# A change to a kernel

A Trainium2 kernel in Tile for eight cores. Each change is traced through the code before it is run; then its result is given, and at the end why.

## The inputs

From the reference program:

~~~python
D_MODEL = 1024
BATCH = 1
SEQ = 512
DEPTH = 1
D_MIX = D_MODEL
D_ATTN = D_MIX // 2
D_POOL = D_MIX - D_ATTN
HEAD_DIM = 64
ATTN_HEADS = D_ATTN // HEAD_DIM
DILATED_PATTERNS = ((128, 1), (512, 4), (2048, 16))
WBLK = 128
POOL_WINDOWS = (2, 4, 8, 16)
N_POOL_GROUPS = len(POOL_WINDOWS)
POOL_GROUP_DIM = D_POOL // N_POOL_GROUPS
PEER_HEADS = 8
N_KEYS = 128
N_EXPERTS = N_KEYS * N_KEYS
PEER_TOPK = 16
PEER_QDIM = 256
PEER_HALF = PEER_QDIM // 2
TOKEN_CHUNK = 128
EPS = 1e-6
NEG = -1e30
kernel_name = "hymba_dilated_pool_peer_block"
_drawn_inputs = setup_float32
def setup_float32(seed: int = 0) -> dict:
    key = jax.random.key(0)
    ks = jax.random.split(key, 13)
    f32 = jnp.float32
    x = jax.random.normal(ks[0], (BATCH, SEQ, D_MODEL), f32)
    norm_mix = 1.0 + 0.1 * jax.random.normal(ks[1], (DEPTH, D_MODEL), f32)
    w_in = jax.random.normal(ks[2], (DEPTH, D_MODEL, 3 * D_ATTN + D_POOL), f32) * D_MODEL ** -0.5
    w_pool = jax.random.normal(ks[3], (DEPTH, N_POOL_GROUPS, POOL_GROUP_DIM, POOL_GROUP_DIM), f32) * POOL_GROUP_DIM ** -0.5
    pool_scale = 1.0 + 0.1 * jax.random.normal(ks[4], (DEPTH, D_POOL), f32)
    w_out = jax.random.normal(ks[5], (DEPTH, D_MIX, D_MODEL), f32) * D_MIX ** -0.5
    norm_ffn = 1.0 + 0.1 * jax.random.normal(ks[6], (DEPTH, D_MODEL), f32)
    w_query = jax.random.normal(ks[7], (DEPTH, D_MODEL, PEER_HEADS * PEER_QDIM), f32) * D_MODEL ** -0.5
    sub_keys = jax.random.normal(ks[8], (DEPTH, PEER_HEADS, 2, N_KEYS, PEER_HALF), f32) * PEER_HALF ** -0.5
    expert_u = jax.random.normal(ks[9], (DEPTH, N_EXPERTS, D_MODEL), f32) * D_MODEL ** -0.5
    expert_v = jax.random.normal(ks[10], (DEPTH, N_EXPERTS, D_MODEL), f32) * PEER_TOPK ** -0.5
    norm_final = 1.0 + 0.1 * jax.random.normal(ks[11], (D_MODEL,), f32)
    return {"x": x, "norm_mix": norm_mix, "w_in": w_in, "w_pool": w_pool, "pool_scale": pool_scale,
            "w_out": w_out, "norm_ffn": norm_ffn, "w_query": w_query, "sub_keys": sub_keys,
            "expert_u": expert_u, "expert_v": expert_v, "norm_final": norm_final}
def setup_float32(seed=0):
    import zlib
    import numpy as np
    out = dict(_drawn_inputs(seed))
    spreads = {}
    factors = {}
    for name, (base, spread) in spreads.items():
        noise = np.random.default_rng([zlib.crc32(name.encode()), seed]).standard_normal(out[name].shape)
        drawn = base * np.exp(spread * noise) if base else spread * noise
        out[name] = __import__('jax').numpy.asarray(drawn.astype(out[name].dtype))
    for name, factor in factors.items():
        out[name] = (out[name] * factor).astype(out[name].dtype)
    return out
def setup_inputs():
    return {k: jnp.asarray(v).astype(jnp.bfloat16) for k, v in setup_float32(0).items()}
~~~

## The kernel

This version passes the check below.

~~~python
import numpy as np
import ml_dtypes
from concourse import mybir, bass
BF = mybir.dt.bfloat16
F32 = mybir.dt.float32
I32 = mybir.dt.int32
ALU = mybir.AluOpType
ACTF = mybir.ActivationFunctionType
RSQRT = ACTF.Abs_reciprocal_sqrt
AX = mybir.AxisListType
ALL = ("core_a", "core_b", "hbm")
NEG = -1e30
EPS = 1e-6
bf = ml_dtypes.bfloat16
def input_shard_spec():
    return {
        "expert_u": (None, ALL, None),
        "expert_v": (None, ALL, None),
        "w_query": (None, None, ALL),
        "sub_keys": (None, ALL, None, None, None),
    }
def _consts():
    q = np.arange(128)[:, None]
    k = np.arange(128)[None, :]
    def lnc(off):
        d = q - k + 128 * off
        c = ((d >= 0) & (d <= 128)).astype(int) + ((d >= 0) & (d % 4 == 0)) + ((d >= 0) & (d % 16 == 0))
        m = np.where(c > 0, np.log(np.maximum(c, 1)), NEG).astype(np.float32)
        hi = m.astype(bf)
        lo = np.where(c > 0, m - hi.astype(np.float32), 0.0).astype(bf)
        return hi, lo
    m0, m1, m2 = lnc(0), lnc(1), lnc(2)
    mask = np.concatenate([np.concatenate([m2[x], m1[x], m0[x]], 1) for x in range(2)], 1)
    p = np.arange(128)
    sel = (p[:, None] % 16 == np.arange(16)[None, :]).astype(np.float32)
    pat = np.concatenate([(p[:, None] // 8) == (p[None, :] // 8), (p[:, None] // 4) == (p[None, 0:64] // 4)], 1) / 1024.0
    code = np.broadcast_to(np.array([a * 16 + b for a, b in _cand()], np.float32), (128, 50))
    cb = np.concatenate([sel.astype(bf), pat.astype(bf), code.astype(bf)], 1)
    bands = np.zeros((8, 128, 288), np.float32)
    inv = np.zeros((8, 64, 129), np.float32)
    for c in range(8):
        w = (2, 4, 8, 16)[c // 2]
        s = np.arange(128)[:, None]
        t = np.arange(128)[None, :]
        band = ((t - s >= 0) & (t - s < w)).astype(np.float32)
        eye = np.eye(128)
        bands[c, :, 0:128] = band - eye * np.minimum(t + 1, w)
        bands[c, :, 128:256] = band - eye * w
        bands[c, :, 256:272] = (t + 128 - s < w)[:, 0:16]
        bands[c, :, 272:288] = p[:, None] == 16 * c + np.arange(16)[None, :]
        inv[c, :, 0:128] = 1.0 / np.minimum(np.arange(128) + 1, w)
        inv[c, :, 128] = 1.0 / w
    return mask.astype(bf), cb, bands.astype(bf), inv
def _cand():
    out = [(0, b) for b in range(16)]
    out += [(a, 0) for a in range(1, 16)]
    out += [(1, b) for b in range(1, 8)]
    out += [(2, b) for b in range(1, 5)]
    out += [(3, b) for b in range(1, 4)]
    out += [(4, b) for b in range(1, 3)]
    out += [(a, 1) for a in range(5, 8)]
    return out
def kernel(tc, ins, outs):
    nc = tc.nc
    V, S, P, T = nc.vector, nc.scalar, nc.gpsimd, nc.tensor
    G8 = [list(range(8))]
    mask_n, cb_n, bands_n, inv_n = _consts()
    mask_d = nc.inline_tensor(mask_n, name="c_mask")
    cb_d = nc.inline_tensor(cb_n, name="c_bf")
    bands_d = nc.inline_tensor(bands_n, name="c_band")
    inv_d = nc.inline_tensor(inv_n, name="c_inv")
    SYNC = mybir.DependencyInfo(mybir.DependencyClass.Sync, mybir.DependencyReason.DATA)
    stream = []
    def paced(depth, **kw):
        d = nc.sync.dma_start(**kw)
        if len(stream) >= depth:
            tc.add_manual_dep(d.ins, stream[-depth].ins.name, SYNC, reason="pace the weight stream")
        stream.append(d)
        return d
    ET = mybir.EngineType
    with tc.sbuf_pool(name="sb", bufs=1) as sb, tc.psum_pool(name="ps", bufs=1) as ps, \
            tc.manual_schedule(engines={ET.PE, ET.Activation, ET.DVE, ET.Pool, ET.SP}):
        def bank(dt, n, name, tag="b", bufs=5):
            return ps.tile([128, n], dt, name=name, tag=tag, bufs=bufs)
        def after(d, instr):
            tc.add_manual_dep(d.ins, instr.ins.name, SYNC, reason="hold the weight stream")
        x = sb.tile([128, 4, 1024], BF, name="x", tag="t8", bufs=3)
        xv = ins["x"][0].rearrange("(a p) d -> p a d", p=128)
        ident_t = sb.tile([128, 128], BF, name="ident")
        ident = ident_t[:]
        vec = sb.tile([20, 128], BF, name="vec")
        nc.sync.dma_start(out=x[:, 0, :], in_=xv[:, 0, :])
        nc.sync.dma_start(out=x[:, 1, :], in_=xv[:, 1, :])
        nc.scalar.dma_start(out=vec[0:8], in_=ins["norm_mix"][0].rearrange("(a p) -> a p", p=128))
        nc.sync.dma_start(out=x[:, 2, :], in_=xv[:, 2, :])
        pid = nc.sync.partition_id()
        win = sb.tile([128, 8, 4, 64], BF, name="win", tag="s4")
        wv = ins["w_in"][0].rearrange("(a p) (k c) -> p a k c", p=128, k=4)
        for k in range(4):
            if k == 2:
                nc.sync.dma_start(out=x[:, 3, :], in_=xv[:, 3, :])
            nc.sync.dma_start(out=win[:, :, k, :], in_=wv[:, :, k, bass.ds(pid * 64, 64)])
        mask_t = sb.tile([128, 768], BF, name="mask")
        nc.sync.dma_start(out=mask_t[:], in_=mask_d[:, :])
        mask = mask_t[:]
        bands = sb.tile([128, 288], BF, name="bands", tag="bands", bufs=1)
        inv = sb.tile([128, 129], F32, name="inv", tag="inv", bufs=1)
        epst = sb.tile([128, 1], F32, name="epst")
        V.memset(epst[:], EPS)
        diagc = sb.tile([128, 128], I32, name="diagc")
        P.iota(diagc[:], pattern=[[1, 128]], base=0, channel_multiplier=-1)
        dummy = sb.tile([128, 1], F32, name="dummy")
        def preload(func):
            S.activation(out=dummy[:], in_=epst[:], func=func)
        preload(RSQRT)
        wrm = sb.tile([128, 512], BF, name="wrm")
        V.memset(wrm[:], 0.0)
        V.tensor_scalar(ident, diagc[:], 0, None, op0=ALU.is_equal)
        def stir(n):
            pw = bank(F32, 512, "pw")
            for _ in range(n):
                T.matmul(pw[:], wrm[:, 0:128], wrm[:], start=True, stop=True)
        stir(5)
        onesf_t = sb.tile([128, 128], F32, name="onesf")
        V.memset(onesf_t[:], 1.0)
        onesf = onesf_t[:]
        onesb_t = sb.tile([128, 128], BF, name="onesb")
        V.memset(onesb_t[:], 1.0)
        onesb = onesb_t[:]
        qsc = sb.tile([128, 1], F32, name="qsc")
        V.memset(qsc[0:64], 0.125)
        V.memset(qsc[64:128], 1.0)
        kz = sb.tile([128, 512], BF, name="kz", tag="kz", bufs=1)
        V.memset(kz[64:128], 0.0)
        wpool = sb.tile([128, 4, 2, 128], BF, name="wpool", tag="wpool", bufs=1)
        smalls = [(vec[8:16], ins["norm_ffn"][0].rearrange("(a p) -> a p", p=128)),
                  (vec[16:20], ins["pool_scale"][0].rearrange("(a p) -> a p", p=128)),
                  (bands[:], bands_d[bass.ds(pid, 1), :, :].rearrange("o p f -> (o p) f")),
                  (inv[64:128], inv_d[bass.ds(pid, 1), :, :].rearrange("o p f -> (o p) f"))]
        big = []
        wo = []
        for c in range(2):
            w = sb.tile([128, 4, 1024], BF, name="w4", tag="w4", bufs=4)
            for g in range(2):
                r = c * 512 + g * 256
                big.append((w[:, 2 * g:2 * g + 2], ins["w_out"][0, r:r + 256].rearrange("(h p) d -> p h d", p=128)))
            wo += [w[:, r, :] for r in range(4)]
        woa, wop = wo[0:4], wo[4:8]
        big.insert(2, (wpool[64:128], ins["w_pool"][0].rearrange("g (h p) d -> p g h d", h=2)))
        dg = sb.tile([128, 4, 128], F32, name="dg", tag="un", bufs=3)
        u0 = sb.tile([128, 2, 1024], BF, name="un", tag="un", bufs=3)
        big.insert(3, (u0[:], ins["expert_u"][0].rearrange("(a p) c -> p a c", p=128)[:, 0:2, :]))
        for n, (o, i) in enumerate(big):
            paced(3, out=o, in_=i)
            for o, i in smalls[2 * n:2 * n + 2]:
                nc.sync.dma_start(out=o, in_=i)
        vecT = sb.tile([128, 20], BF, name="vecT")
        gmix, gffn, pscale = vecT[:, 0:8], vecT[:, 8:16], vecT[:, 16:20]
        ss = sb.tile([128, 4], F32, name="ss")
        rstd = sb.tile([128, 4], F32, name="rstd")
        xT = sb.tile([128, 8, 512], BF, name="xT", tag="t8", bufs=3)
        winb = sb.tile([128, 8, 256], BF, name="winb", tag="g4", bufs=4)
        def fold(E, k):
            E.tensor_tensor(winb[:, :, k * 64:(k + 1) * 64], win[:, :, k, :],
                            gexp[:], op=ALU.mult)
        def root(a0, a1):
            S.activation(out=rstd[:, a0:a1], in_=ss[:, a0:a1], func=RSQRT, scale=1.0 / 1024, bias=epst[:])
        prb = [bank(F32, 256, "prb") for _ in range(2)]
        def diag(a):
            S.mul(dg[:, a, :], ident, rstd[:, a:a + 1])
        def rowscale(a):
            T.matmul(prb[a // 2][:, a % 2 * 128:a % 2 * 128 + 128], onesf, dg[:, a, :], start=True, stop=True)
        def square(a):
            sq = sb.tile([128, 1024], BF, name="sq", tag="s2", bufs=4)
            S.activation(out=sq[:], in_=x[:, a, :], func=ACTF.Square, accum_out=ss[:, a:a + 1])
        pvec = ps.tile([128, 20], BF, name="pvec", tag="f", bufs=1)
        T.transpose(pvec[:, 0:8], vec[0:8], ident[0:8, 0:8])
        V.tensor_copy(gmix, pvec[:, 0:8])
        gexp = sb.tile([128, 8, 64], BF, name="gexp", tag="s2", bufs=4)
        V.tensor_copy(gexp[:], gmix.unsqueeze(2).to_broadcast([128, 8, 64]))
        def tokens(a):
            pt = ps.tile([128, 8, 128], BF, name="pt", tag="t", bufs=2)
            for k in range(8):
                T.transpose(pt[:, k, :], x[:, a, k * 128:(k + 1) * 128], ident)
            V.tensor_copy(xT[:, :, a * 128:(a + 1) * 128], pt[:])
        for a in range(3):
            tokens(a)
            square(a)
            if a == 1:
                fold(V, 0)
                root(0, 2)
                diag(0)
                diag(1)
        fold(V, 1)
        rowscale(0)
        rowscale(1)
        square(3)
        root(2, 4)
        diag(2)
        tokens(3)
        V.tensor_scalar(dg[:, 3, :], ident, rstd[:, 3:4], None, op0=ALU.mult)
        fold(V, 2)
        fold(V, 3)
        P.memset(wpool[0:64], 0.0)
        pqk = bank(F32, 512, "pqk")
        def qk(c, k0, k1):
            for k in range(k0, k1):
                T.matmul(pqk[:, c], winb[:, k, 0:128], xT[:, k, c], start=(k == 0), stop=(k == 7))
        rb = sb.tile([128, 512], F32, name="rb", tag="s2", bufs=4)
        c3, c4 = slice(0, 384), slice(384, 512)
        qk(c3, 0, 8)
        qk(c4, 0, 3)
        S.copy(rb[:, 0:256], prb[0][:])
        rowscale(2)
        rowscale(3)
        S.copy(rb[:, 256:512], prb[1][:])
        qk(c4, 3, 8)
        qT = sb.tile([128, 512], BF, name="qT", tag="qT", bufs=1)
        preload(ACTF.Exp)
        for c in (slice(0, 256), slice(256, 512)):
            V.scalar_tensor_tensor(kz[0:64, c], pqk[64:128, c], 1.0, rb[64:128, c], op0=ALU.mult, op1=ALU.mult)
        for c in (slice(384, 512), slice(0, 384)):
            V.scalar_tensor_tensor(qT[:, c], pqk[:, c], qsc[:], rb[:, c], op0=ALU.mult, op1=ALU.mult)
        ORD = (3, 2, 1, 0)
        psc, mx, den, pe, pn, ptp, pT = [[None] * 4 for _ in range(7)]
        prob = sb.tile([128, 8, 512], BF, name="prob", tag="t8", bufs=3)
        def masks(a):
            n = (a + 1) * 128
            psc[a] = bank(F32, 512, "psc")
            m = min(n, 384)
            for x in range(2):
                T.matmul(psc[a][:, n - m:n], ident, mask[:, x * 384 + 384 - m:x * 384 + 384], start=(x == 0), stop=False)
                if a == 3:
                    T.matmul(psc[a][:, 0:128], ident, mask[:, x * 384:x * 384 + 128], start=False, stop=False)
        def score(a):
            n = (a + 1) * 128
            T.matmul(psc[a][:, 0:n], qT[:, a * 128:(a + 1) * 128], kz[:, 0:n], start=False, stop=True)
        def peak(a):
            n = (a + 1) * 128
            mx[a] = sb.tile([128, 1], F32, name="mx", bufs=4)
            V.tensor_reduce(mx[a][:], psc[a][:, 0:n], axis=AX.X, op=ALU.max, negate=True)
        def expo(a):
            n = (a + 1) * 128
            pe[a] = prob[:, a]
            den[a] = sb.tile([128, 1], F32, name="den", bufs=4)
            S.activation(out=pe[a][:, 0:n], in_=psc[a][:, 0:n], func=ACTF.Exp, bias=mx[a][:], accum_out=den[a][:])
        msend = sb.tile([128, 8, 4, 16], BF, name="msend")
        po = [None] * 4
        sends = []
        def norm(a):
            n = (a + 1) * 128
            pn[a] = prob[:, 4 + a]
            V.reciprocal(den[a][:], den[a][:])
            d = V.tensor_scalar(pn[a][:, 0:n], pe[a][:, 0:n], den[a][:], None, op0=ALU.mult)
            return d
        def spread(a):
            ptp[a] = ps.tile([128, 4, 128], BF, name="ptp", tag="t", bufs=2)
            for b in range(a + 1):
                T.transpose(ptp[a][:, b, :], pn[a][:, b * 128:(b + 1) * 128], ident)
        def flip(a):
            pT[a] = prob[:, a].rearrange("p (b q) -> p b q", b=4)
            V.tensor_copy(pT[a][:, 0:a + 1, :], ptp[a][:, 0:a + 1, :])
        def windows(pwin, a0, a1):
            if a0 == 0:
                T.matmul(pwin[:, 0, :], vz[:, 0, :], bands[:, 0:128], start=True, stop=True)
            for a in range(max(a0, 1), a1):
                T.matmul(pwin[:, a, :], vz[:, a, :], bands[:, 128:256], start=True, stop=False)
                T.matmul(pwin[:, a, 0:16], vz[:, a - 1, :], bands[:, 256:272], start=False, stop=True)
        def window123(pwin):
            S.mul(msend[64:128, :, 1:4, :].rearrange("p s a j -> p a s j"),
                  pwin[64:128, 1:4, :].rearrange("p a (s j) -> p a s j", j=16), inv[64:128, 128:129])
        def window0(pwin):
            sends.append(V.tensor_tensor(msend[64:128, :, 0, :], pwin[64:128, 0, :].rearrange("p (s j) -> p s j", j=16),
                                         inv[64:128, 0:128].rearrange("p (s j) -> p s j", j=16), op=ALU.mult))
        def attend(a):
            if a % 2:
                po[a] = bank(F32, 256, "po")
            p_ = po[a | 1][:, a % 2 * 128:a % 2 * 128 + 128]
            for b in range(a + 1):
                T.matmul(p_, vz[:, b, :], pT[a][:, b, :], start=(b == 0), stop=(b == a))
            if a % 2 == 0:
                sends.append(S.copy(msend[0:64, :, a:a + 2, :].rearrange("p s a j -> p a s j"),
                                    po[a | 1][0:64, :].rearrange("p (a s j) -> p a s j", a=2, j=16)))
        vz = sb.tile([128, 4, 128], BF, name="vz")
        pvz = [ps.tile([128, 2, 128], F32, name="pvz", tag="f", bufs=1), None]
        def values(a):
            for k in range(8):
                T.matmul(pvz[a // 2][:, a % 2, :], xT[:, k, a * 128:(a + 1) * 128], winb[:, k, 128:256],
                         start=(k == 0), stop=(k == 7))
        def scale_values(a):
            S.mul(vz[:, a, :], pvz[a // 2][:, a % 2, :], rstd[:, a:a + 1])
        masks(3)
        masks(2)
        masks(1)
        pvz[1] = ps.tile([128, 2, 128], F32, name="pvz2", tag="b", bufs=5)
        score(3)
        peak(3)
        expo(3)
        masks(0)
        score(2)
        peak(2)
        expo(2)
        score(1)
        peak(1)
        expo(1)
        score(0)
        values(0)
        values(1)
        scale_values(0)
        scale_values(1)
        values(2)
        norm(3)
        peak(0)
        expo(0)
        norm(2)
        spread(3)
        values(3)
        scale_values(2)
        scale_values(3)
        flip(3)
        spread(2)
        norm(1)
        flip(2)
        norm(0)
        pwin = ps.tile([128, 4, 128], F32, name="pwin", tag="f", bufs=1)
        windows(pwin, 0, 2)
        spread(1)
        windows(pwin, 2, 4)
        window123(pwin)
        flip(1)
        spread(0)
        attend(3)
        flip(0)
        attend(2)
        attend(1)
        window0(pwin)
        attend(0)
        uv = ins["expert_u"][0].rearrange("(a p) c -> p a c", p=128)
        vv = ins["expert_v"][0].rearrange("(a p) c -> p a c", p=128)
        un = []
        def load_u(g, dep=None, depth=2):
            u = sb.tile([128, 2, 1024], BF, name="un", tag="un", bufs=3)
            d = paced(depth, out=u[:], in_=uv[:, 2 * g:2 * g + 2, :])
            if dep is not None:
                after(d, dep)
            un.append(u)
        un.append(u0)
        u1 = sb.tile([128, 2, 1024], BF, name="un", tag="un", bufs=3)
        un.append(u1)
        paced(3, out=u1[:, 0, 0:512], in_=uv[:, 2, 0:512])
        after(paced(3, out=u1[:, 0, 512:1024], in_=uv[:, 2, 512:1024]), sends[-1])
        paced(5, out=u1[:, 1], in_=uv[:, 3, :])
        keys = sb.tile([128, 2, 128], BF, name="keys")
        wq = sb.tile([128, 8, 256], BF, name="wq")
        paced(4, out=wq[:], in_=ins["w_query"][0].rearrange("(a p) c -> p a c", p=128))
        u34 = sb.tile([128, 4, 1024], BF, name="u34", tag="t8", bufs=3)
        ud = []
        def load_ud(g, u=None, dep=None, depth=2):
            if u is None:
                u = sb.tile([128, 2, 1024], BF, name="ud", tag="un", bufs=3)[:]
            for q in range(4):
                kw = dict(out=u[32 * q:32 * q + 32].rearrange("p a (e c) -> p (a e) c", e=4),
                          in_=ins["expert_u"][0][g * 256:(g + 1) * 256, q * 256:(q + 1) * 256].rearrange("(a p) c -> p a c", p=32))
                if q == 0:
                    d = paced(depth, **kw)
                    if dep is not None:
                        after(d, dep)
                else:
                    d = nc.sync.dma_start(**kw)
                    if q == 3:
                        stream[-1] = d
            ud.append(u)
            return d
        load_u(2, None, 3)
        identf = sb.tile([128, 128], F32, name="identf")
        P.tensor_copy(identf[:], ident)
        mrecv = sb.tile([128, 8, 64], BF, name="mrecv")
        pieces = ((0, 2, 1), (2, 4, 15), (4, 8, 18))
        halls = [sb.tile([128, 8, b - a, 64], BF, name=f"hall{a}") for a, b, _ in pieces]
        def hall(k, n=1):
            i = min(k // 2, 2)
            return halls[i][:, :, k - 2 * i:k - 2 * i + n, :]
        lrecv = sb.tile([128, 192], BF, name="lrecv")
        gx = [sb.tile([128, 8, 16, 16], BF, name=f"gx{t}") for t in range(4)]
        yrecv = [sb.tile([128, 8, 128], BF, name=f"yr{t}") for t in range(3)]
        ylast = [sb.tile([128, 768 if h == 0 else 256], BF, name=f"yl{h}") for h in range(2)]
        frecv = [sb.tile([128, 8, 128], BF, name=f"fr{t}") for t in range(3)]
        fr3 = sb.tile([64, 8, 256], BF, name="fr3")
        frecv += [fr3[0:32], fr3[32:64]]
        shared = [mrecv[:], lrecv[:]] + [h[:] for h in halls] + [g[:] for g in gx] + [y[:] for y in yrecv + ylast] + [f[:] for f in frecv]
        with tc.collective(replica_groups=G8, shared_outs=shared, sems=19) as cc:
            cc.remote_dma_broadcast_einops(mrecv[:], msend[:].rearrange("p s t j -> p s (t j)"),
                                           remote_sem=cc.sems[0], rearrange="R p S f -> S p R f")
            cc.wait_inc(cc.sems[0], 16, acquire=[mrecv[:]])
            iotab = sb.tile([128, 128, 16], BF, name="iotab")
            P.iota(iotab[:], pattern=[[1, 128], [0, 16]], base=0, channel_multiplier=0, allow_small_or_imprecise_dtypes=True)
            iota16 = sb.tile([128, 16, 16], BF, name="iota16")
            P.iota(iota16[:], pattern=[[1, 16], [0, 16]], base=0, channel_multiplier=0, allow_small_or_imprecise_dtypes=True)
            uT = sb.tile([128, 16, 8, 128], BF, name="uT")
            def flop_u(e, tag="t"):
                pu = ps.tile([128, 8, 128], BF, name="pu", tag=tag, bufs=2 if tag == "t" else 5)
                for k in range(8):
                    T.transpose(pu[:, k, :], un[e // 2][:, e % 2, k * 128:(k + 1) * 128], ident)
                return pu
            def keep_u(e, pu, E):
                (V.tensor_copy if E is V else S.copy)(uT[:, e], pu[:])
            def prep_u(e, E, tag="t"):
                keep_u(e, flop_u(e, tag), E)
            pv2 = ps.tile([128, 20], BF, name="pv2", tag="t", bufs=2)
            T.transpose(pv2[:], vec[:], ident[0:20, 0:20])
            V.tensor_copy(vecT[:, 8:20], pv2[:, 8:20])
            pxo = ps.tile([128, 8, 64], F32, name="pxo", tag="t", bufs=2)
            for k in range(8):
                for a in range(4):
                    T.matmul(pxo[:, k, a * 16:(a + 1) * 16], x[:, a, k * 128:(k + 1) * 128], bands[:, 272:288], start=True, stop=True)
            xoT = sb.tile([128, 8, 64], BF, name="xoT")
            V.tensor_copy(xoT[:], pxo[:])
            groups = ((0, 4), (4, 7), (7, 8))
            preload(RSQRT)
            px2s = [bank(F32, 64 * (k1 - k0), "px2") for k0, k1 in groups]
            prep_u(0, S)
            pmx = bank(F32, 256, "pmx")
            for g in range(4):
                for h in range(2):
                    T.matmul(pmx[:, g * 64:(g + 1) * 64], wpool[:, g, h, :], mrecv[:, 2 * g + h, :],
                             start=(h == 0), stop=(h == 1))
            mpair = sb.tile([128, 4, 64], BF, name="mpair")
            mr = mrecv[0:64].rearrange("p (g h) t -> p g h t", h=2)
            for h in range(2):
                V.tensor_copy(mpair[64 * h:64 * h + 64], mr[:, :, h, :])
            mixT = sb.tile([128, 4, 64], BF, name="mixT")
            V.tensor_tensor(mixT[:], pmx[:].rearrange("p (g t) -> p g t", g=4),
                            pscale.unsqueeze(2).to_broadcast([128, 4, 64]), op=ALU.mult)
            x2T = sb.tile([128, 8, 64], F32, name="x2T")
            sqT = sb.tile([128, 8, 64], BF, name="sqT")
            x2g = sb.tile([128, 8, 64], F32, name="x2g", tag="s2", bufs=4)
            def px2(k):
                g = 0 if k < 4 else 1 if k < 7 else 2
                return px2s[g][:, (k - groups[g][0]) * 64:(k - groups[g][0] + 1) * 64]
            def proj_a(k):
                for r in range(4):
                    T.matmul(px2(k), woa[r][:, k * 128:(k + 1) * 128], mpair[:, r, :], start=(r == 0 and k < 4), stop=False)
            def proj_p(k):
                for g in range(4):
                    T.matmul(px2(k), wop[g][:, k * 128:(k + 1) * 128], mixT[:, g, :], start=False,
                             stop=(g == 3 and k not in (4, 5)))
            def sums(g):
                ks = slice(*groups[g])
                v = px2s[g][:].rearrange("p (k t) -> p k t", t=64)
                if g == 0:
                    V.tensor_tensor(x2T[:, ks], v, xoT[:, ks], op=ALU.add)
                    v = x2T[:, ks]
                S.activation(out=sqT[:, ks], in_=v, func=ACTF.Square)
                V.tensor_tensor(x2g[:, ks], v, gffn[:, ks].unsqueeze(2).to_broadcast([128, groups[g][1] - groups[g][0], 64]), op=ALU.mult)
            def keep_sums(g):
                V.tensor_copy(x2T[:, slice(*groups[g])], px2s[g][:].rearrange("p (k t) -> p k t", t=64))
            proj_a(0)
            for g in (1, 2):
                T.matmul(px2s[g][:], ident, xoT[:, groups[g][0]:groups[g][1], :], start=True, stop=False)
            for k in (4, 5, 6, 7):
                proj_a(k)
            proj_p(0)
            proj_p(4)
            for k in (1, 2, 3):
                proj_a(k)
                proj_p(k)
            for k in (5, 6, 7):
                proj_p(k)
            sums(0)
            sums(1)
            sums(2)
            pu1 = flop_u(1)
            pss = bank(F32, 64, "pss")
            for k in range(8):
                T.matmul(pss[:], onesb, sqT[:, k, :], start=(k == 0), stop=(k == 7))
            r2 = sb.tile([128, 64], F32, name="r2")
            S.activation(out=r2[:], in_=pss[:], func=RSQRT, scale=1.0 / 1024, bias=epst[:])
            hfT = sb.tile([128, 8, 64], BF, name="hfT", tag="qT", bufs=1)
            for (k0, k1, sem), hp in zip(pieces, halls):
                h_done = V.tensor_tensor(hfT[:, k0:k1], x2g[:, k0:k1], r2[:].unsqueeze(1).to_broadcast([128, k1 - k0, 64]), op=ALU.mult)
                cc.remote_dma_broadcast_einops(hp[:].rearrange("p r k t -> p r (k t)"),
                                               hfT[:, k0:k1].rearrange("p k t -> p (k t)"),
                                               remote_sem=cc.sems[sem], repeat="R p f -> S p R f")
                cc.wait_inc(cc.sems[sem], 16, acquire=[hp[:]])
            keep_u(1, pu1, V)
            prep_u(2, S)
            prep_u(3, V, "b")
            def flip_u(e):
                V.transpose(out=uT[:, e].rearrange("p k (a c) -> p a k c", a=4),
                            in_=ud[e // 2 - 3][:, e % 2].rearrange("p (a k c) -> p a k c", a=4, k=8))
            sc = sb.tile([128, 4, 2, 128], I32, name="sc", tag="s4")
            keep_sums(1)
            keep_sums(2)
            prep_u(4, S, "b")
            prep_u(5, V)
            preload(ACTF.Gelu)
            load_ud(3, u34[:, 0:2, :], h_done, 3)
            load_ud(4, u34[:, 2:4, :], None, 3)
            paced(2, out=keys[:], in_=ins["sub_keys"][0, 0].rearrange("p k c -> k p c"))
            load_ud(5, depth=4)
            cb = sb.tile([128, 258], BF, name="cb")
            paced(3, out=cb[:], in_=cb_d[:, :])
            keyc_t = sb.tile([128, 128], I32, name="keyc")
            P.iota(keyc_t[:], pattern=[[1, 128]], base=0, channel_multiplier=0)
            keyc = keyc_t[:]
            code_t = sb.tile([128, 50], I32, name="code")
            P.tensor_copy(code_t[:], cb[:, 208:258])
            code = code_t[:]
            pat_t = sb.tile([128, 192], F32, name="pat")
            P.tensor_copy(pat_t[:], cb[:, 16:208])
            pat = [pat_t[:, 0:128], pat_t[0:64, 128:192]]
            sel_t = sb.tile([128, 4, 16, 4], BF, name="sel")
            P.memset(sel_t[:], 0.0)
            for kk in range(4):
                P.tensor_copy(sel_t[:, kk, :, kk], cb[:, 0:16])
            sel = sel_t[:].rearrange("p a j k -> p a (j k)")
            qr = sb.tile([128, 2, 4, 128], BF, name="qr", tag="s2", bufs=4)
            pqs = [bank(F32, 512, "pq") for _ in range(2)]
            for k0, k1, _ in pieces:
                for p_ in range(2):
                    for k in range(k0, k1):
                        T.matmul(pqs[p_][:], wq[:, k, p_ * 128:(p_ + 1) * 128], hall(k)[:, :, 0, :], start=(k == 0), stop=(k == 7))
            for p_ in range(2):
                pq = pqs[p_]
                qr_done = S.copy(qr[:, p_].rearrange("p t (r j) -> p r t j", r=8),
                       pq[:].rearrange("p (r t j) -> p r t j", r=8, t=4))
            hallp = sb.tile([128, 4, 8, 2, 64], BF, name="hallp", tag="t8", bufs=3)
            for g in range(4):
                for q in range(4):
                    d = (nc.sync if q % 2 else nc.gpsimd).dma_start(
                        out=hallp[32 * g:32 * g + 32, q].rearrange("p r h t -> p r (h t)"),
                        in_=hall(2 * g, 2)[32 * q:32 * q + 32].rearrange("p r h t -> p r (h t)"))
                    if g == q == 0:
                        after(d, qr_done)
            for g in range(6, 8):
                load_ud(g)
            vt = []
            for g in range(8):
                if g % 2 == 0:
                    w = sb.tile([128, 4, 1024], BF, name="w4", tag="w4", bufs=4)
                h = g % 2 * 2
                paced(2, out=w[:, h:h + 2], in_=vv[:, 2 * g:2 * g + 2, :])
                vt += [w[:, h, :], w[:, h + 1, :]]
            gfin4 = sb.tile([64, 256], BF, name="gfin4")
            paced(2, out=gfin4[:], in_=ins["norm_final"].rearrange("(k c) -> k c", k=4).unsqueeze(0).to_broadcast([16, 4, 256]))
            gfin = sb.tile([128, 128], BF, name="gfin")
            paced(2, out=gfin[:], in_=ins["norm_final"].rearrange("(k c) -> k c", k=8).unsqueeze(0).to_broadcast([16, 8, 128]))
            act = [sb.tile([128, 8, 4, 128], BF, name="act", tag="t8", bufs=3) for _ in range(2)]
            def hidden(e):
                pa = bank(F32, 512, "pa")
                for k in range(8):
                    T.matmul(pa[:], uT[:, e, k, :], hall(k)[:, :, 0, :] if e < 6 else hallp[:, k % 4, :, k // 4, :], start=(k == 0), stop=(k == 7))
                S.activation(out=act[e // 8][:, e % 8].rearrange("p t (r j) -> p r t j", r=8),
                             in_=pa[:].rearrange("p (r t j) -> p r t j", r=8, t=4), func=ACTF.Gelu)
            for e in range(6, 12):
                flip_u(e)
            hidden(0)
            pk = ps.tile([128, 2, 128], BF, name="pk", tag="f", bufs=1)
            for p_ in range(2):
                T.transpose(pk[:, p_, :], keys[:, p_, :], ident)
            keysT = sb.tile([128, 2, 128], BF, name="keysT")
            S.copy(keysT[:], pk[:])
            hidden(1)
            for t2 in range(2):
                psr = bank(F32, 512, "psr")
                for t in range(2):
                    for p_ in range(2):
                        c = (t * 2 + p_) * 128
                        T.matmul(psr[:, c:c + 128], qr[:, p_, t2 * 2 + t, :], keysT[:, p_, :], start=True, stop=True)
                V.scalar_tensor_tensor(sc[:, t2 * 2:t2 * 2 + 2].rearrange("p t h k -> p (t h) k"),
                                       psr[:].bitcast(I32).rearrange("p (c k) -> p c k", k=128), -128,
                                       keyc.unsqueeze(1).to_broadcast([128, 4, 128]),
                                       op0=ALU.bitwise_and, op1=ALU.bitwise_or)
            top = sb.tile([128, 4, 2, 16], F32, name="top", tag="inv", bufs=1)
            scf = sc[:].bitcast(F32)
            def top16(views):
                for o, v in views:
                    V.max(out=o[:, 0:8], in_=v)
                for o, v in views:
                    V.match_replace(out=v, in_to_replace=o[:, 0:8], in_values=v, imm_value=-3.0e38)
                for o, v in views:
                    V.max(out=o[:, 8:16], in_=v)
            for t in range(4):
                top16([(top[:, t, p_], scf[:, t, p_, :]) for p_ in range(2)])
                if t >= 2:
                    flip_u(10 + t)
            idx = sb.tile([128, 4, 2, 16], I32, name="idx")
            V.tensor_scalar(idx[:], top[:].bitcast(I32), 127, None, op0=ALU.bitwise_and)
            idxe = sb.tile([128, 4, 2, 16, 16], BF, name="idxe", tag="g4", bufs=4)
            for p_ in range(2):
                P.tensor_copy(idxe[:, :, p_], idx[:, :, p_, :].unsqueeze(3).to_broadcast([128, 4, 16, 16]))
            cand = sb.tile([128, 4, 50], F32, name="cand")
            def seg(o, n, a0, a1, b0, b1):
                ta = top[:, :, 0, a0:a1]
                tb = top[:, :, 1, b0:b1]
                if a1 - a0 == 1:
                    ta = ta.to_broadcast([128, 4, n])
                if b1 - b0 == 1:
                    tb = tb.to_broadcast([128, 4, n])
                V.tensor_tensor(cand[:, :, o:o + n], ta, tb, op=ALU.add)
            seg(0, 16, 0, 1, 0, 16)
            seg(16, 15, 1, 16, 0, 1)
            seg(31, 7, 1, 2, 1, 8)
            seg(38, 4, 2, 3, 1, 5)
            seg(42, 3, 3, 4, 1, 4)
            seg(45, 2, 4, 5, 1, 3)
            seg(47, 3, 5, 8, 1, 2)
            cp = sb.tile([128, 4, 50], I32, name="cp")
            V.scalar_tensor_tensor(cp[:], cand[:].bitcast(I32), -256, code.unsqueeze(1).to_broadcast([128, 4, 50]),
                                   op0=ALU.bitwise_and, op1=ALU.bitwise_or)
            cpf = cp[:].bitcast(F32)
            best = sb.tile([128, 4, 16], F32, name="best")
            top16([(best[:, t], cpf[:, t, :]) for t in range(4)])
            gt = sb.tile([128, 4, 16], F32, name="gt")
            V.tensor_tensor(gt[:], best[:], best[:, :, 0:1].to_broadcast([128, 4, 16]), op=ALU.subtract)
            pos = sb.tile([128, 4, 2, 16], I32, name="pos")
            bi = best[:].bitcast(I32)
            V.tensor_scalar(pos[:, :, 0], bi, 255, 4, op0=ALU.bitwise_and, op1=ALU.logical_shift_right)
            V.tensor_scalar(pos[:, :, 1], bi, 15, None, op0=ALU.bitwise_and)
            posb = sb.tile([128, 8, 16], BF, name="posb")
            V.tensor_copy(posb[:], pos[:].rearrange("p t h k -> p (t h) k"))
            lst = sb.tile([128, 3, 4, 16], BF, name="lst")
            idxv = idxe[:].rearrange("p t h a k -> p (t h) a k")
            eqs = sb.tile([128, 8, 16, 16], BF, name="eq", tag="g4", bufs=4)
            def gather(E, t0, t1):
                n = 2 * (t1 - t0)
                c = slice(2 * t0, 2 * t1)
                eq = eqs[:, c]
                V.tensor_tensor(eq, posb[:, c].unsqueeze(2).to_broadcast([128, n, 16, 16]),
                                iota16[:].unsqueeze(1).to_broadcast([128, n, 16, 16]), op=ALU.is_equal)
                E.tensor_tensor(eq, eq, idxv[:, c], op=ALU.mult)
                for w in (8, 4, 2):
                    E.tensor_tensor(eq[:, :, 0:w], eq[:, :, 0:w], eq[:, :, w:2 * w], op=ALU.add)
                e4 = eq.rearrange("p (t h) a k -> p t h a k", h=2)
                E.tensor_tensor(lst[:, 0:2, t0:t1].rearrange("p h t k -> p t h k"), e4[:, :, :, 0], e4[:, :, :, 1], op=ALU.add)
            gather(P, 3, 4)
            gather(V, 0, 3)
            gs = sb.tile([128, 4], F32, name="gs")
            for e in range(2, 5):
                hidden(e)
            S.activation(out=gt[:], in_=gt[:], func=ACTF.Exp)
            V.tensor_reduce(gs[:], gt[:], axis=AX.X, op=ALU.add)
            V.reciprocal(gs[:], gs[:])
            V.tensor_tensor(lst[:, 2], gt[:], gs[:].unsqueeze(2).to_broadcast([128, 4, 16]), op=ALU.mult)
            for e in range(5, 11):
                hidden(e)
            lsend = sb.tile([16, 8, 4, 3, 16], BF, name="lsend", tag="s4")
            for t2 in range(2):
                pl = ps.tile([128, 8, 128], BF, name="pl", tag="t", bufs=2)
                for t in range(2):
                    for f in range(3):
                        T.transpose(pl[0:16, t * 3 + f, :], lst[:, f, t2 * 2 + t, :], ident)
                for t in range(2):
                    V.tensor_copy(lsend[:, :, t2 * 2 + t].rearrange("k s f j -> k f s j"),
                                  pl[0:16, t * 3:t * 3 + 3, :].rearrange("k f (s j) -> k f s j", s=8))
            flip_u(14)
            flip_u(15)
            cc.remote_dma_broadcast_einops(lrecv[:], lsend[:].rearrange("k s t f j -> k s (t f j)"),
                                           remote_sem=cc.sems[2], rearrange="R k S f -> S (R k) f")
            cc.wait_inc(cc.sems[2], 16, acquire=[lrecv[:]])
            lf = lrecv[:].rearrange("p (t f j) -> p t f j", t=4, f=3)
            oij = []
            def onehots(t, j0=0, j1=16):
                if j0 == 0:
                    oi = sb.tile([128, 128, 16], BF, name="oi", tag="g4", bufs=4)
                    oj = sb.tile([128, 128, 16], BF, name="oj", tag="g4", bufs=4)
                    oij.append((oi, oj))
                oi, oj = oij[t]
                js = slice(j0, j1)
                bc = lambda f: lf[:, t, f, js].unsqueeze(1).to_broadcast([128, 128, j1 - j0])
                V.tensor_tensor(oj[:, :, js], iotab[:, :, js], bc(1), op=ALU.is_equal)
                V.tensor_tensor(oi[:, :, js], iotab[:, :, js], bc(0), op=ALU.is_equal)
                V.tensor_tensor(oj[:, :, js], oj[:, :, js], bc(2), op=ALU.mult)
            gsends = {}
            def dense(t, j4s):
                oi, oj = oij[t]
                if j4s[0] == 0:
                    gsends[t] = sb.tile([128, 8, 16, 16], BF, name="gsend", tag="un", bufs=3)
                gsend = gsends[t]
                for j4 in j4s:
                    pg = ps.tile([128, 4, 128], F32, name="pg", tag="t", bufs=2)
                    for j1 in range(4):
                        j = j4 * 4 + j1
                        T.matmul(pg[:, j1, :], oj[:, :, j], oi[:, :, j], start=True, stop=True)
                    S.copy(gsend[:, :, :, j4 * 4:j4 * 4 + 4].rearrange("p s i j -> p j s i"),
                           pg[:].rearrange("p j (s i) -> p j s i", s=8))
                if j4s[-1] == 3:
                    cc.remote_dma_broadcast_einops(gx[t][:].rearrange("p r i j -> p r (i j)"),
                                                   gsend[:].rearrange("p s i j -> p s (i j)"),
                                                   remote_sem=cc.sems[3 + t], rearrange="R p S f -> S p R f")
                    cc.wait_inc(cc.sems[3 + t], 16, acquire=[gx[t][:]])
            def gate(t, h):
                av = act[h][:, :, t, :].rearrange("p e (r j) -> p e r j", r=8)
                V.tensor_tensor(av, av, gx[t][:, :, h * 8:h * 8 + 8, :].rearrange("p r e j -> p e r j"), op=ALU.mult)
            onehots(0, 0, 8)
            onehots(0, 8, 16)
            onehots(1)
            onehots(2)
            x2b = sb.tile([128, 512], F32, name="x2b", tag="s2", bufs=4)
            V.transpose(out=x2b[:], in_=x2T[:].rearrange("p k t -> p (k t)"))
            x2d = nc.dram_tensor("x2_rows", [4, 32, 8, 2, 32], F32)
            d_out = paced(2, out=x2d.rearrange("q r k h s -> (q r) (k h s)"), in_=x2b[:])
            x2r = sb.tile([128, 3, 128], F32, name="x2r", tag="wpool", bufs=1)
            x2l = sb.tile([64, 2, 128], F32, name="x2l", tag="kz", bufs=1)
            def rows(t):
                return x2d[:, t % 2 * 16:t % 2 * 16 + 16, :, t // 2, :]
            for t in range(3):
                d = paced(2, out=x2r[:, t, :].rearrange("p (q s) -> p q s", q=4), in_=rows(t).rearrange("q j k s -> (j k) q s"))
                tc.add_manual_dep(d.ins, d_out.ins.name, SYNC, reason="rows written")
            for m in range(2):
                d = paced(2, out=x2l[:, m, :].rearrange("p (q s) -> p q s", q=4),
                          in_=rows(3).rearrange("q j (k m) s -> m (j k) q s", m=2)[m])
                tc.add_manual_dep(d.ins, d_out.ins.name, SYNC, reason="rows written")
            hidden(11)
            hidden(12)
            dense(0, (0, 1))
            hidden(13)
            dense(0, (2, 3))
            hidden(14)
            dense(1, (0, 1))
            gate(0, 0)
            hidden(15)
            dense(1, (2, 3))
            gate(0, 1)
            onehots(3)
            py = [None] * 4
            def value(t, es, hs=(0, 1)):
                if es[0] == 0:
                    if hs[0] == 0:
                        py[t] = [None, None]
                    for h in hs:
                        py[t][h] = bank(F32, 512, "py")
                for e in es:
                    for h in hs:
                        T.matmul(py[t][h][:], act[e // 8][:, e % 8, t, :], vt[e][:, h * 512:(h + 1) * 512],
                                 start=(e == 0), stop=(e == 15))
            def reduce_out(t):
                ysend = sb.tile([128, 8, 128], BF, name="ysend", tag="s2", bufs=4)
                yf = ysend[:].rearrange("p k c -> p (k c)")
                S.copy(yf[:, 0:512], py[t][0][:])
                V.tensor_copy(yf[:, 512:1024], py[t][1][:])
                cc.remote_dma_broadcast_einops(yrecv[t][:], ysend[:], remote_sem=cc.sems[7 + t],
                                               rearrange="R (S p) k f -> S (p k) R f")
                cc.wait_inc(cc.sems[7 + t], 16, acquire=[yrecv[t][:]])
            def send_half(h, ysend):
                sem = cc.sems[10 if h == 0 else 16]
                cc.remote_dma_broadcast_einops(ylast[h][:], ysend[:], remote_sem=sem, rearrange="R (S p) f -> S (R p) f")
                cc.wait_inc(sem, 16, acquire=[ylast[h][:]])
            fin = {}
            def squares(t, y, n, c):
                fs = sb.tile([128, 1], F32, name="fs", bufs=2)
                fsq = sb.tile([128, 256], BF, name="fsq", tag="bands", bufs=1)
                S.activation(out=fsq[0:n, 0:c], in_=y, func=ACTF.Square, accum_out=fs[0:n])
                fin[t] = y, fs
            def total(t):
                acc = sb.tile([128, 128], F32, name="acc", bufs=2)
                V.tensor_reduce(acc[:], yrecv[t][:].rearrange("p r f -> p f r"), axis=AX.X, op=ALU.add)
                V.tensor_tensor(acc[:], acc[:], x2r[:, t, :], op=ALU.add)
                squares(t, acc[:], 128, 128)
            def total_last(part):
                if part == 0:
                    fin[3] = ps.tile([64, 256], F32, name="px3", tag="f", bufs=1)
                    T.matmul(fin[3][:], identf[0:64, 0:64], x2l[:].rearrange("p m c -> p (m c)"), start=True, stop=False)
                for kk in ((0, 1, 2), (3,))[part]:
                    T.matmul(fin[3][:], sel[:, kk, :], ylast[part][:, kk % 3 * 256:kk % 3 * 256 + 256],
                             start=False, stop=(kk == 3))
                if part == 1:
                    squares(3, fin[3][:], 64, 256)
            def finish(t):
                y, fs = fin[t]
                n, c, k = (64, 256, 4) if t == 3 else (128, 128, 8)
                if t == 3:
                    yg = sb.tile([64, 256], F32, name="yg", tag="qT", bufs=1)
                    V.tensor_tensor(yg[:], y, gfin4[:], op=ALU.mult)
                pfs = bank(F32, 1, "pfs")
                T.matmul(pfs[0:n], pat[t // 3], fs[0:n], start=True, stop=True)
                fr = sb.tile([128, 1], F32, name="frs", bufs=2)
                S.activation(out=fr[0:n], in_=pfs[0:n], func=RSQRT, bias=epst[0:n])
                fo = sb.tile([128, 256], BF, name="fo", bufs=2)
                ov = outs[0][0, t * 128:(t + 1) * 128].rearrange("(r j) (k c) -> (j k) r c", r=8, k=k)
                if t < 3:
                    V.scalar_tensor_tensor(fo[:, 0:c], y, fr[:], gfin[:], op0=ALU.mult, op1=ALU.mult)
                else:
                    S.mul(fo[0:32], yg[0:32], fr[0:32])
                    V.tensor_scalar(fo[32:64], yg[32:64], fr[32:64], None, op0=ALU.mult)
                for p0, p1, sem in (((0, n, 11 + t),) if t < 3 else ((0, 32, 14), (32, 64, 17))):
                    cc.remote_dma_broadcast_einops(frecv[t + p0 // 32][:], fo[p0:p1, 0:c], remote_sem=cc.sems[sem],
                                                   repeat="R p f -> S p R f")
                    cc.wait_inc(cc.sems[sem], 16, acquire=[frecv[t + p0 // 32][:]])
                    nc.sync.dma_start(out=ov[p0:p1], in_=frecv[t + p0 // 32][:])
            preload(RSQRT)
            value(0, range(0, 8))
            dense(2, (0, 1))
            gate(1, 0)
            gate(1, 1)
            value(0, range(8, 16))
            dense(2, (2, 3))
            reduce_out(0)
            for c in range(2):
                value(1, range(c * 4, c * 4 + 4))
                dense(3, (c * 2,))
                dense(3, (c * 2 + 1,))
            gate(2, 0)
            gate(2, 1)
            total(0)
            value(1, range(8, 12))
            finish(0)
            value(1, range(12, 16))
            reduce_out(1)
            gate(3, 0)
            gate(3, 1)
            value(2, range(0, 10))
            total(1)
            value(2, range(10, 14))
            finish(1)
            value(2, range(14, 16))
            reduce_out(2)
            value(3, range(0, 12), (0,))
            total(2)
            value(3, range(12, 16), (0,))
            pq4 = [bank(F32, n, "pq4") for n in (256, 128, 128)]
            def value_last(parts):
                for e in range(16):
                    for h in parts:
                        c0, n = ((512, 256), (768, 128), (896, 128))[h]
                        T.matmul(pq4[h][:], act[e // 8][:, e % 8, 3, :], vt[e][:, c0:c0 + n], start=(e == 0), stop=(e == 15))
            yh0 = sb.tile([128, 768], BF, name="yh0", tag="s2", bufs=4)
            V.tensor_copy(yh0[:, 0:512], py[3][0][:])
            value_last((0,))
            finish(2)
            S.copy(yh0[:, 512:768], pq4[0][:])
            send_half(0, yh0)
            value_last((1, 2))
            yh1 = sb.tile([128, 256], BF, name="yh1", tag="s2", bufs=4)
            S.copy(yh1[:, 0:128], pq4[1][:])
            V.tensor_copy(yh1[:, 128:256], pq4[2][:])
            send_half(1, yh1)
            total_last(0)
            total_last(1)
            finish(3)
~~~

## The check

Each version is built for the chip and then run in the instruction-level simulator with its race detector on. The run must end, and the outputs must be finite and agree with the reference within bounds. A version can fail by a data race, a semaphore race, a deadlock, NaN or inf, wrong values, a read of memory that it has not written, or a refusal by the build. The simulator fills memory that was never written with NaN and refuses most reads of bytes that still belong to an earlier tile. Tile gives a tile its slot at its first write; tiles of one tag take their slots in the order in which the code first writes them, while other ready work may be reordered; a deadlock over slots is found when the kernel is built. The race detector takes semaphore waits and drains, with what follows from them, as order. Queue order serves between TensorE's matmuls and transposes, except in the row-tile case below; on another engine it does not order a compute instruction's write after an earlier compute instruction's read, whatever the distance. It also counts as data races, when nothing orders them, two engines on one PSUM bank and 32-partition quadrant, reads included; two matmuls from different row tiles of one tiling mode into one bank and quadrant; and two Pool instructions in which different Q7 cores both read or both write the same 16 partitions, the cores being counted from each operand's start partition. A wait on an engine's compute instruction covers its earlier compute instructions. Most reads of SBUF or PSUM bytes last written under another tensor's name are refused, padding included.

## Change 1, to the kernel above

~~~diff
--- before.py
+++ after.py
@@ -355,23 +355,25 @@
         paced(4, out=wq[:], in_=ins["w_query"][0].rearrange("(a p) c -> p a c", p=128))
         u34 = sb.tile([128, 4, 1024], BF, name="u34", tag="t8", bufs=3)
         ud = []
-        def load_ud(g, u=None, dep=None, depth=2):
+        def load_ud(g, u=None, dep=None, depth=2, qs=(0, 1, 2, 3)):
             if u is None:
                 u = sb.tile([128, 2, 1024], BF, name="ud", tag="un", bufs=3)[:]
-            for q in range(4):
+            for q in qs:
                 kw = dict(out=u[32 * q:32 * q + 32].rearrange("p a (e c) -> p (a e) c", e=4),
                           in_=ins["expert_u"][0][g * 256:(g + 1) * 256, q * 256:(q + 1) * 256].rearrange("(a p) c -> p a c", p=32))
-                if q == 0:
+                if q == qs[0]:
                     d = paced(depth, **kw)
                     if dep is not None:
                         after(d, dep)
                 else:
                     d = nc.sync.dma_start(**kw)
-                    if q == 3:
+                    if q == qs[-1]:
                         stream[-1] = d
-            ud.append(u)
+            if qs[-1] == 3:
+                ud.append(u)
             return d
         load_u(2, None, 3)
+        load_ud(3, u34[:, 0:2, :], None, 3, (0, 1))
         identf = sb.tile([128, 128], F32, name="identf")
         P.tensor_copy(identf[:], ident)
         mrecv = sb.tile([128, 8, 64], BF, name="mrecv")
@@ -494,7 +496,7 @@
             prep_u(4, S, "b")
             prep_u(5, V)
             preload(ACTF.Gelu)
-            load_ud(3, u34[:, 0:2, :], h_done, 3)
+            load_ud(3, u34[:, 0:2, :], h_done, 3, (2, 3))
             load_ud(4, u34[:, 2:4, :], None, 3)
             paced(2, out=keys[:], in_=ins["sub_keys"][0, 0].rearrange("p k c -> k p c"))
             load_ud(5, depth=4)
@@ -695,34 +697,18 @@
             onehots(0, 0, 8)
             onehots(0, 8, 16)
             onehots(1)
-            onehots(2)
-            x2b = sb.tile([128, 512], F32, name="x2b", tag="s2", bufs=4)
-            V.transpose(out=x2b[:], in_=x2T[:].rearrange("p k t -> p (k t)"))
-            x2d = nc.dram_tensor("x2_rows", [4, 32, 8, 2, 32], F32)
-            d_out = paced(2, out=x2d.rearrange("q r k h s -> (q r) (k h s)"), in_=x2b[:])
-            x2r = sb.tile([128, 3, 128], F32, name="x2r", tag="wpool", bufs=1)
-            x2l = sb.tile([64, 2, 128], F32, name="x2l", tag="kz", bufs=1)
-            def rows(t):
-                return x2d[:, t % 2 * 16:t % 2 * 16 + 16, :, t // 2, :]
-            for t in range(3):
-                d = paced(2, out=x2r[:, t, :].rearrange("p (q s) -> p q s", q=4), in_=rows(t).rearrange("q j k s -> (j k) q s"))
-                tc.add_manual_dep(d.ins, d_out.ins.name, SYNC, reason="rows written")
-            for m in range(2):
-                d = paced(2, out=x2l[:, m, :].rearrange("p (q s) -> p q s", q=4),
-                          in_=rows(3).rearrange("q j (k m) s -> m (j k) q s", m=2)[m])
-                tc.add_manual_dep(d.ins, d_out.ins.name, SYNC, reason="rows written")
             hidden(11)
             hidden(12)
+            hidden(13)
             dense(0, (0, 1))
-            hidden(13)
             dense(0, (2, 3))
             hidden(14)
+            gate(0, 0)
+            gate(0, 1)
+            hidden(15)
             dense(1, (0, 1))
-            gate(0, 0)
-            hidden(15)
             dense(1, (2, 3))
-            gate(0, 1)
-            onehots(3)
+            onehots(2)
             py = [None] * 4
             def value(t, es, hs=(0, 1)):
                 if es[0] == 0:
@@ -793,6 +779,22 @@
             dense(2, (0, 1))
             gate(1, 0)
             gate(1, 1)
+            onehots(3)
+            x2b = sb.tile([128, 512], F32, name="x2b", tag="s2", bufs=4)
+            V.transpose(out=x2b[:], in_=x2T[:].rearrange("p k t -> p (k t)"))
+            x2d = nc.dram_tensor("x2_rows", [4, 32, 8, 2, 32], F32)
+            d_out = paced(2, out=x2d.rearrange("q r k h s -> (q r) (k h s)"), in_=x2b[:])
+            x2r = sb.tile([128, 3, 128], F32, name="x2r", tag="wpool", bufs=1)
+            x2l = sb.tile([64, 2, 128], F32, name="x2l", tag="kz", bufs=1)
+            def rows(t):
+                return x2d[:, t % 2 * 16:t % 2 * 16 + 16, :, t // 2, :]
+            for t in range(3):
+                d = paced(2, out=x2r[:, t, :].rearrange("p (q s) -> p q s", q=4), in_=rows(t).rearrange("q j k s -> (j k) q s"))
+                tc.add_manual_dep(d.ins, d_out.ins.name, SYNC, reason="rows written")
+            for m in range(2):
+                d = paced(2, out=x2l[:, m, :].rearrange("p (q s) -> p q s", q=4),
+                          in_=rows(3).rearrange("q j (k m) s -> m (j k) q s", m=2)[m])
+                tc.add_manual_dep(d.ins, d_out.ins.name, SYNC, reason="rows written")
             value(0, range(8, 16))
             dense(2, (2, 3))
             reduce_out(0)
~~~

### Trace

1. The diff, hunk by hunk.
   - `load_ud` gains `qs`. It paces the first quarter, records the last in `stream[-1]`, and appends to `ud` only when `qs[-1] == 3`.
   - A new call after `load_u(2, None, 3)` writes quarters 0 and 1 (partitions 0-63) of `u34[:, 0:2, :]`, tag `t8`, without `h_done`.
   - The later `load_ud(3, ...)` writes only quarters 2 and 3.
   - `onehots(2)` (tag `g4`) moves from before `hidden(11)` to after `dense(1, (2, 3))`.
   - The block `x2b`/`x2d`/`x2r`/`x2l` (tags `s2`, `wpool`, `kz`) moves to after `gate(1, 1)`, behind `onehots(3)`.
   - `hidden(13)` moves before `dense(0, (0, 1))`. Both `gate(0, 0)` and `gate(0, 1)` now stand between `hidden(14)` and `hidden(15)`. `dense(1, ...)` follows `hidden(15)`.
   - `onehots(3)` moves from after `gate(0, 1)` to after `gate(1, 1)`.

2. Does the split `load_ud` keep the list and the bytes right? The first call has `qs=(0,1)`: q=0 goes through `paced(3)`, q=1 is a plain `nc.sync.dma_start` that replaces `stream[-1]`; `qs[-1]` is 1, so nothing is appended. The second has `qs=(2,3)`: q=2 is paced and held by `h_done`, q=3 replaces `stream[-1]`, and the view is appended once. So `ud[0]` is expert pair 3, and `flip_u(6)` still indexes `ud[6 // 2 - 3]` = `ud[0]`. The writes cover partitions 0-31, 32-63, 64-95 and 96-127 exactly once each. `flip_u(6)` reads all of them under the name `u34` after both calls. Correct.

3. Can the earlier first write of `u34` lock up the `t8` slots? The first three `t8` tiles, `x`, `xT` and `prob`, fill the 3 slots, and `u34` is the fourth. Whichever slot it inherits, the latest last reader among them is the `pxo` matmul set reading `x`. Those matmuls need `x`, `bands` and a `t` PSUM slot. The DMAs for `x` and `bands` sit earlier on SP. The preceding PE work uses `vec`, `win` and `mask`, all earlier too. `paced(3)` waits on the third entry from the end, the `u1[:, 1]` load, which is already issued. No cycle passes through the new DMA.

4. Do the moved `onehots(2)` and `onehots(3)` close a cycle through `g4`? The first writes run `winb`, `idxe`, `eq`, `oj0`, then `oi0`, `oj1`, `oi1`, `oj2`, `oi2`, `oj3`, `oi3`, 4 slots. `oj2` and `oi2` need slots freed by `dense(0)`; `oj3` and `oi3` need `dense(1)`. `dense(0)` and `dense(1)` now precede `onehots(2)` in the text, and neither reads `oj2`. `dense(2, (0, 1))` comes after `onehots(2)`, and `dense(3, ...)` after `onehots(3)`. The VectorE stream ahead of `onehots(2)` holds the two gates of tile 0, which need `gx[0]`; that needs `dense(0)` on each core, which of the `onehots` calls needs only `onehots(0)`. The order of first writes within the tag is unchanged. No cycle.

5. Is `x2b` late for its readers? It is first written after `qr` and before the first `ysend`, the same `s2` sequence as before. `x2T` is complete after `keep_sums(2)`. `total(0)` reads `x2r` after `reduce_out(0)`, later in the text than the five row loads, and each row load keeps its manual dependency on `d_out`. `x2l` is read by `total_last(0)`, near the end. `x2r` takes the slot of `wpool`, whose last read is the `pmx` matmuls; `x2l` takes that of `kz`, last read by `score(0)`. This closes.

6. Does `gate(0, 0)` have all its operands? It uses `av = act[h][:, :, t, :]` with h=0, t=0: `act[0][:, 0:8, 0, :]`, written by `hidden(0)` to `hidden(7)` through `act[e // 8][:, e % 8]`. All eight precede it, and `gx[0]` is acquired by `wait_inc(cc.sems[3], 16, ...)` in `dense(0, (2, 3))`. Sound.

7. Does `gate(0, 1)` have all its operands? With h=1, t=0 the view is `act[1][:, :, 0, :]`; the second index is a full slice of 8 experts. Its writers are `hidden(8)` → index 0, `hidden(9)` → 1, a middle trip `hidden(12)` → 4, `hidden(14)` → 6, and `hidden(15)` → `15 // 8` = 1, `15 % 8` = 7. In the new text, `hidden(14)` is followed by `gate(0, 0)`, `gate(0, 1)` and only then `hidden(15)`. So `V.tensor_tensor(av, av, gx[0]..., op=ALU.mult)` reads `act[1][:, 7, 0, :]`, 128 bf16 elements per partition, before anything has written them as `act`.

8. Could dependency tracking put `hidden(15)` first? Dependencies are formed from the traced order: the gate's access comes first, so the later `S.activation` into `act[1][:, 7]` becomes a write after it, never a source for it. PE, Activation and DVE are also under `manual_schedule`. The gate therefore runs first on every schedule.

9. What do those bytes hold? `act[1]` is the seventh `t8` tile on 3 slots, after `x`, `xT`, `prob`, `u34`, `hallp` and `act[0]`. Its slot is a reused one, and its column 7 still holds bytes last written under an earlier tile's name. The check refuses such a read.

10. Would values survive if the read were let through? `hidden(15)` would then overwrite `act[1][:, 7, 0, :]` with the ungated Gelu output, and `value(0, range(8, 16))` would multiply it by `vt[15]`. The first token tile would be wrong. This lies after the refused read.

11. Gates of later tiles: `gate(1, 1)`, `gate(2, 1)` and `gate(3, 1)` all follow `hidden(15)`, so only tile 0 is affected.

12. Weighing: the slot, pacing and list questions all close. The certain fault is `gate(0, 1)` ahead of `hidden(15)`, met on every schedule as a read of another tile's leftover bytes; the wrong values in step 10 come later. The forecast is a refused read at that gate.

Verdict before the run: it reads memory that it has not written, or goes out of bounds (chance of passing: 3 in 100).

### Result

The version read memory that it had not written, or went out of bounds.

~~~text
concourse.bass_interp.WorkerFailure: Worker process crashed during simulation: 2 (exit code 1), 3 (exit code 1), 4 (exit code 1), 5 (exit code 1), 6 (exit code 1)
Worker 2 raised RuntimeError: Attempt to read data for sbuf tensor act_736 (id: 102) accessed memory that's potentially conflicting with
- u34_393 (line 356, id: 52)
(The other workers' errors are in this exception's `raised`, and on stderr.)
~~~

## Trying a fix

Steps 7 to 9 of the trace found this fault. `act_736` is `act[1]`, whose expert column 7 `gate(0, 1)` reads before `hidden(15)` writes it; `u34_393` is the earlier `t8` tile whose bytes remain there. The repair puts `hidden(15)` ahead of that gate alone.

~~~diff
--- before.py
+++ after.py
@@ -705,6 +705,6 @@
             hidden(14)
             gate(0, 0)
+            hidden(15)
             gate(0, 1)
-            hidden(15)
             dense(1, (0, 1))
             dense(1, (2, 3))
~~~

All eight writers of `act[1]` now precede its first gate, so VectorE waits for the ScalarE Gelu of `hidden(15)` and reads only `act` bytes. `hidden(15)` needs `uT`, `hallp` and a `b` bank, none of which depends on that gate, so no cycle is added. The early `u34` load and the moved row loads were not shown clean by the stopped run; both appear ordered, leaving a small risk of a hidden second fault. Chance of passing: 92 in 100.

The patched version passed the check.

The pass confirms the order of `hidden(15)` and `gate(0, 1)` and shows no second fault behind it; the patched version was not run on a chip. The patch cures the fault and adds only the order that the gate's data needs. It gives up one part of the change: both gates of tile 0 standing ahead of `hidden(15)`. No run tested the split `load_ud` or the moved row loads alone.

## Why change 1 failed

The deciding rule comes from the check: most reads of SBUF or PSUM bytes last written under another tensor's name are refused, and VectorE's read in `gate(0, 1)` is one of them. Dependencies follow the traced order, so a writer placed after its reader is only held behind that read and never supplies it. Before the change, `hidden(15)` stood ahead of `gate(0, 1)` in the code, which made the gate wait for it.

A chip would be harmed too, as the code shows (not run): `hidden(15)` overwrites the gated block with ungated Gelu output, and `value(0, range(8, 16))` uses it for token tile 0.

The trace in hindsight. The forecast before the first run was right. Step 7 decided it, and step 9 gave the form of the refusal. The wrong values of step 10 come from the same misorder, so the patch removes their source as well. The patched version keeps the split `load_ud`, the later `onehots(2)` and `onehots(3)`, and the moved `x2b` block, so the doubts of steps 2 to 5 close in the simulator for these parts together.

To carry over. When producer and consumer calls are reordered in a schedule, expand every slice the consumer reads into the calls that write each index, and check that the last of them still comes before it in traced order.
